# A change to a kernel

A Trainium2 kernel in Tile. Each change is traced through the code before it is run; then its result is given, and at the end why.

## The inputs

From the reference program:

~~~python
D_MODEL = 1024
BATCH = 1
SEQ = 1024
DEPTH = 2
GRID_W = 64
CTX_LEN = 256
HEAD_DIM = 64
RWKV_HEADS = 6
GQA_Q_HEADS = 6
GQA_KV_HEADS = 2
GQA_REP = GQA_Q_HEADS // GQA_KV_HEADS
NA_HEADS = 4
RWKV_W = RWKV_HEADS * HEAD_DIM
GQA_W = GQA_Q_HEADS * HEAD_DIM
GQA_KV_W = GQA_KV_HEADS * HEAD_DIM
NA_W = NA_HEADS * HEAD_DIM
D_MIX = RWKV_W + GQA_W + NA_W
DECAY_RANK = 32
ICLR_RANK = 32
RWKV_CONV_W = 3 * RWKV_W + 2 * DECAY_RANK + 2 * ICLR_RANK
RWKV_SPLIT = (RWKV_W, 2 * RWKV_W, 3 * RWKV_W, 3 * RWKV_W + 2 * DECAY_RANK)
_SPLIT_SIZES = (RWKV_CONV_W, RWKV_W, GQA_W, GQA_KV_W, GQA_KV_W, GQA_W, NA_W, NA_W, NA_W, NA_W)
D_IN = sum(_SPLIT_SIZES)
SPLIT_POINTS = tuple(int(s) for s in np.cumsum(_SPLIT_SIZES)[:-1])
Q_BLOCK = 128
NA_WIN_ROWS = 8
NA_WIN_COLS = 16
ROPE_THETA = 10000.0
DEEPNORM_ALPHA = (2 * DEPTH) ** 0.25
DEEPNORM_BETA = (8 * DEPTH) ** -0.25
LN_EPS = 1e-5
RMS_EPS = 1e-6
GN_EPS = 64e-5
kernel_name = 'hymba_style_rwkv7_gqa_natten_dit'
def setup_inputs(seed: int = 0) -> dict:
    key = jax.random.key(seed)
    ks = jax.random.split(key, 24)
    def n(k, shape):
        return jax.random.normal(k, shape, jnp.float32)
    inv_d = D_MODEL ** -0.5
    return {
        'x': n(ks[0], (BATCH, SEQ, D_MODEL)),
        'c': n(ks[1], (BATCH, D_MODEL)),
        'ctx': n(ks[2], (BATCH, CTX_LEN, D_MODEL)),
        'c_ctx': n(ks[3], (D_MODEL,)),
        'w_mod': n(ks[4], (DEPTH, D_MODEL, 3 * D_MODEL)) * (0.5 * inv_d),
        'b_mod': 0.01 * n(ks[5], (DEPTH, 3 * D_MODEL)),
        'w_in': n(ks[6], (DEPTH, D_MODEL, D_IN)) * inv_d,
        'w_out': n(ks[7], (DEPTH, D_MIX, D_MODEL)) * (DEEPNORM_BETA * D_MIX ** -0.5),
        'rwkv_conv': jnp.array([0.25, 0.5, 0.25], jnp.float32)[None, :, None]
                     + 0.05 * n(ks[8], (DEPTH, 3, RWKV_CONV_W)),
        'decay_w0': n(ks[9], (DEPTH, 2, RWKV_W)),
        'decay_w2': 0.1 * n(ks[10], (DEPTH, 2, DECAY_RANK, RWKV_W)),
        'iclr_a0': 0.5 * n(ks[11], (DEPTH, 2, RWKV_W)),
        'iclr_a2': 0.1 * n(ks[12], (DEPTH, 2, ICLR_RANK, RWKV_W)),
        'rwkv_k_k': 0.85 + 0.05 * n(ks[13], (DEPTH, RWKV_W)),
        'rwkv_k_a': 1.0 + 0.05 * n(ks[14], (DEPTH, RWKV_W)),
        'rwkv_r_k': 0.1 * n(ks[15], (DEPTH, RWKV_HEADS, HEAD_DIM)),
        'rwkv_gn_g': 1.0 + 0.05 * n(ks[16], (DEPTH, RWKV_W)),
        'rwkv_gn_b': 0.01 * n(ks[17], (DEPTH, RWKV_W)),
        'gqa_q_norm': 1.0 + 0.05 * n(ks[18], (DEPTH, HEAD_DIM)),
        'gqa_k_norm': 1.0 + 0.05 * n(ks[19], (DEPTH, HEAD_DIM)),
        'na_rpb': 0.1 * n(ks[20], (DEPTH, NA_HEADS, 2 * NA_WIN_ROWS - 1, 2 * NA_WIN_COLS - 1)),
        'ln_g': 1.0 + 0.05 * n(ks[21], (DEPTH, D_MODEL)),
        'ln_b': 0.01 * n(ks[22], (DEPTH, D_MODEL)),
    }
def setup_inputs(seed=0):
    import zlib
    import numpy as np
    out = dict(_drawn_inputs(seed))
    spreads = {}
    factors = {'ctx': 8.0,
     'c_ctx': 5.728,
     'b_mod': 8.0,
     'decay_w2': 8.0,
     'iclr_a0': 3.971,
     'iclr_a2': 4.967,
     'rwkv_k_k': 29.394,
     'rwkv_k_a': 8.0,
     'rwkv_r_k': 2.894,
     'rwkv_gn_g': 8.0,
     'rwkv_gn_b': 64.0,
     'gqa_q_norm': 8.0,
     'gqa_k_norm': 8.0,
     'na_rpb': 64.0,
     'ln_b': 3.888}
    for name, (base, spread) in spreads.items():
        noise = np.random.default_rng([zlib.crc32(name.encode()), seed]).standard_normal(out[name].shape)
        drawn = base * np.exp(spread * noise) if base else spread * noise
        out[name] = __import__('jax').numpy.asarray(drawn.astype(out[name].dtype))
    for name, factor in factors.items():
        out[name] = (out[name] * factor).astype(out[name].dtype)
    return out
~~~

## The kernel

This version passes the check below. Parts that the changes do not touch are left out, as marked.

~~~python
from contextlib import ExitStack
import numpy as np
import concourse.bass as bass
import concourse.tile as tile
from concourse import mybir
F32 = mybir.dt.float32
F32R = mybir.dt.float32r
AF = mybir.ActivationFunctionType
ALU = mybir.AluOpType
AX = mybir.AxisListType
PSUM = bass.MemoryType.PSUM
DRAM = bass.MemoryType.DRAM
# ... lines 13 to 15 left out
TL = 1024
DEPTH = 2
NM = 29
KT = 8
# ... lines 20 to 27 left out
M_R, M_K, M_V, M_DA, M_RG = (0, 1, 2), (3, 4, 5), (6, 7, 8), 9, (10, 11, 12)
# ... lines 29 to 32 left out
def body(tc, a):
    nc = tc.nc
# ... lines 35 to 51 stand in the diff
    for i, e in enumerate((64 * RMS_EPS, RMS_EPS, GN_EPS, LN_EPS / ALPHA ** 2)):
        nc.vector.memset(eps[:, i:i + 1], e)
    dp = const.tile([128, DEPTH, 16], F32, tag="dp", name="dp")
    for l in range(DEPTH):
        nc.vector.tensor_scalar(out=dp[:, l, 0:3], in0=pp[:, l, PC_KA:PC_KA + 3], scalar1=0.5, scalar2=None, op0=ALU.mult)
        nc.vector.tensor_scalar(out=dp[:, l, 3:6], in0=pp[:, l, PC_KA:PC_KA + 3], scalar1=-0.5, scalar2=1.0, op0=ALU.mult, op1=ALU.add)
        nc.vector.tensor_scalar(out=dp[:, l, 12:15], in0=pp[:, l, PC_KK:PC_KK + 3], scalar1=0.5, scalar2=None, op0=ALU.mult)
        nc.vector.tensor_scalar(out=dp[:, l, 6:12], in0=pp[:, l, PC_A0:PC_A0 + 6], scalar1=0.5, scalar2=None, op0=ALU.mult)
# ... lines 60 to 64 left out
    def mod_load(pool, l, g, k, **kw):
        wt = pool.tile([128, 1024], F32, tag="wm", name="wm", **kw)
        nc.sync.dma_start(out=wt, in_=a["wmod"][l, k, :, 1024 * g:1024 * g + 1024])
        return wt
    def mod_mul(pm, k, wt):
        for j in range(4):
            nc.tensor.matmul(out=pm[32 * j:32 * j + 2, 0:256], lhsT=silu[:, k, :], rhs=wt[:, 256 * j:256 * j + 256],
                             start=(k == 0), stop=(k == KT - 1), tile_position=(0, 32 * j))
    def mod_end(pm, new, rowp, l, g):
        rows = [rowp() for h in range(2)]
        for j in range(4):
            nc.scalar.copy(rows[j // 2][0:2, 256 * (j % 2):256 * (j % 2) + 256], pm[32 * j:32 * j + 2, 0:256])
        pt = new()[:, 0:16].rearrange("p (m j) -> p m j", j=2)
# ... lines 78 to 83 stand in the diff
            nc.vector.tensor_scalar(out=mo, in0=mo, scalar1=1.0, scalar2=None, op0=ALU.add)
    def mod_steps(groups, pool, psum, rowp, **kw):
        new = lambda: psum.tile([128, 512], F32, tag="pm", name="pm")
        todo = [(l, g, k) for l, g in groups for k in range(KT)]
        nxt = mod_load(pool, *todo[0], **kw)
        yield nxt
        for i, (l, g, k) in enumerate(todo):
            if k == 0:
                pm = new()
            wt, nxt = nxt, None
            mod_mul(pm, k, wt)
            if i + 1 < len(todo):
                nxt = mod_load(pool, *todo[i + 1], **kw)
# ... lines 97 to 102 stand in the diff
    q_d = dt_("q_d", [10, 64, T])
    k_d = dt_("k_d", [6, 64, T])
# ... lines 105 to 109 left out
    inv_d = dt_("inv_d", [2, 2, 128, 12, 32])
    yg_d = dt_("yg_d", [8, 128, T])
# ... lines 112 to 122 stand in the diff
        hhi = hp.tile([128, KT, T], F32R, tag="hhi", name="hhi")
        hlo = hp.tile([128, KT, T], F32R, tag="hlo", name="hlo")
        return s1, hhi, hlo
    def make_h(cf, hd, b, x, tmp, eng):
        s1, hhi, hlo = hd
        sl = slice(256 * b, 256 * b + 256)
        for k in range(KT):
            sc, sh = cf[k]
            nc.scalar.activation(out=hhi[:, k, sl], in_=x[:, k], func=AF.Identity, scale=sc, bias=sh)
            nc.vector.tensor_scalar(out=tmp[:, k], in0=x[:, k], scalar1=sc, scalar2=sh, op0=ALU.mult, op1=ALU.add)
        eng.tensor_tensor(out=hlo[:, :, sl], in0=tmp, in1=hhi[:, :, sl], op=ALU.subtract)
    def load_weights(l, wp, m):
        wf = wp.tile([128, KT, 128], F32, tag="wf", name="wf", bufs=1)
        nc.sync.dma_start(out=wf, in_=a["win"][l, m].rearrange("p (k c) -> p k c", k=KT))
        wh = wp.tile([128, KT, 128], F32R, tag="wh", name="wh")
        wl = wp.tile([128, KT, 128], F32R, tag="wl", name="wl")
# ... lines 139 to 149 stand in the diff
        sw, wp, wfirst = fw
        wps = [wp]
        s2 = ExitStack()
        sp = s2.enter_context(tc.tile_pool(name=f"s{l}", bufs=2, reuse_waits="tile"))
        lay.update(lowrank(l, const, s2.enter_context(tc.tile_pool(name=f"aw{l}", bufs=1, reuse_waits="tile"))))
        aw = lay["aw"]
        op_ = s1.enter_context(tc.tile_pool(name=f"o{l}", bufs=2, side="right", reuse_waits="tile"))
        pj = s1.enter_context(tc.tile_pool(name=f"pj{l}", bufs=3, space=PSUM, side="right"))
        sq_ = ExitStack()
        pq = sq_.enter_context(tc.tile_pool(name=f"pq{l}", bufs=4, space=PSUM))
        def load_w(m):
            return load_weights(l, wps[-1], m)
        def block(w, b, evac):
            wh, wl = w
# ... lines 164 to 288 left out
        sp = s3.enter_context(tc.tile_pool(name=f"t{l}", bufs=2, reuse_waits="tile"))
# ... lines 290 to 341 left out
        for g in range(4):
            wf = wps[-1].tile([128, 2, 384], F32, tag="wf", name="wf", bufs=1)
# ... lines 344 to 361 left out
        sw.close()
        sq_.close()
        mid()
        wps.append(s1.enter_context(tc.tile_pool(name=f"v{l}", bufs=2, side="right", reuse_waits="tile")))
        for i, m in enumerate(M_NK):
            n_proj(m, 1.0, pair(k_d, 1 + i), allb)
        for i, m in enumerate(M_NQ):
            n_proj(m, 0.125, pair(q_d, 3 + i), blks)
        for i, m in enumerate(M_AG + M_NG):
# ... lines 371 to 381 stand in the diff
                nc.gpsimd.tensor_copy(x[0:1, 0, 0:1], wt[0:1, 0:1])
                nc.sync.dma_start(out=x, in_=a["xT"][:, :, 256 * b:256 * b + 256])
# ... lines 384 to 389 stand in the diff
        with tc.tile_pool(name=f"lr{l}", bufs=2) as lp:
            for dst, src, w0 in ((zw, "w2", 1), (aw, "a2", 0)):
                for d in range(2):
# ... lines 393 to 396 left out
                    nc.vector.tensor_tensor(out=dst[d][32:64, :], in0=s[32:64, :], in1=dst[d][32:64, :], op=ALU.subtract)
# ... lines 398 to 411 left out
    def rwkv(l, lay):
        last = l == DEPTH - 1
        es = ExitStack()
        rp = es.enter_context(tc.tile_pool(name=f"rw{l}", bufs=1, reuse_waits="tile"))
# ... lines 416 to 426 stand in the diff
        msk = rp.tile([128, 2, 64], F32, tag="msk", name="msk")
        nc.sync.dma_start(out=msk, in_=a["msk"])
# ... lines 429 to 463 left out
                ps = pa.tile([128, 384], F32, tag="pp", name="psz")
# ... lines 465 to 470 left out
                cu = pa.tile([128, 3, 4, 32], F32, tag="pp", name="pcu")
# ... lines 472 to 489 left out
            ps = pa.tile([128, 4, 3, 32], F32, tag="pp", name="psl")
# ... lines 491 to 521 left out
        def wave_gram(w):
            for d in range(2):
                g, kb = prep[w]["g"][d], prep[w]["d"][d][0]
                nr = 64 if prep[w]["d"][d][2] is not None else 32
                for h in range(2):
                    js = slice(2 * h, 2 * h + 2)
                    gt = pa.tile([128, 2, 3, 64], F32, tag="pp", name="gt")
# ... lines 529 to 535 left out
                    kt = pa.tile([128, 3, 128], F32, tag="pp", name="kt")
# ... lines 537 to 547 left out
        def wave_inv(w):
            nn = r2.tile([128, 16, 16], F32, tag="nn", name="nn")
            nc.vector.tensor_copy(nn[0:64], lin[0:64].rearrange("p i t -> p t i"))
            nc.vector.tensor_copy(nn[64:128], lin[64:128])
            e = r2.tile([128, 16, 16], F32, tag="e", name="e")
            nc.gpsimd.memset(e, 0.0)
            nc.gpsimd.memset(e.rearrange("p i t -> p (i t)")[:, 0:256:17], 1.0)
            tmp_ = r2.tile([128, 64], F32, tag="tmp", name="tmp")
            for j in range(15):
                n = 15 - j
                tmp = tmp_[:, 0:n * (j + 1)].rearrange("p (n k) -> p n k", k=j + 1)
# ... lines 559 to 565 stand in the diff
                    q = QSA[d][p]
                    for b in range(2):
                        ln = 64 * d + 24 * (1 - p) + 12 * b
                        for ix, src in ((d, e), (1 - d, et)):
                            nc.sync.dma_start(
                                out=inv_d[w % 2, ix, q + 16 * b:q + 16 * b + 16, :, 16 * b:16 * b + 16].rearrange("i c t -> c i t"),
# ... lines 572 to 583 left out
                mg = pa.tile([128, 4, 3, 32], F32, tag="pp", name="mg")
# ... lines 585 to 665 left out
        def out_block(b, odd):
# ... lines 667 to 688 left out
            ps = pa.tile([128, 3, 128], F32, tag="pp", name="pso")
            for c in range(3):
                nc.tensor.transpose(ps[:, c], hv(yb)[:, 128 * c:128 * c + 128], ident)
            for c in range(3):
                nc.scalar.activation(out=y.rearrange("p (c e) v -> p c (e v)", e=2)[:, c], in_=ps[:, c], func=AF.Identity,
                                     scale=pp[:, l, PC_GG + c:PC_GG + c + 1], bias=pp[:, l, PC_GB + c:PC_GB + c + 1])
# ... lines 695 to 706 left out
        for w in range(NW):
# ... lines 708 to 712 left out
            for i, b in enumerate((w, 11 - w) if w > 5 else (0, 1) if w == 1 and not last else ()):
# ... lines 714 to 716 left out
        es.close()
    def attention(l):
        last = l == DEPTH - 1
        lo = TC if last else 0
        es = ExitStack()
# ... lines 722 to 729 stand in the diff
            sg_ = ap2.tile([128, T], F32, tag="stg", name="stg", bufs=1)
            for i in range(2):
                nc.sync.dma_start(out=sg_[64 * i:64 * i + 64, c0:], in_=src[:, c0:])
            return sg_
        def load_k(h):
            sg_ = dup(k_d[h])
            k1 = ap2.tile([128, T], F32R, tag="k1", name="k1")
            k2 = ap2.tile([65, T], F32R, tag="k2", name="k2")
            nc.scalar.copy(k1, sg_)
            nc.gpsimd.tensor_tensor(out=k2[0:64, :], in0=sg_[0:64, :], in1=k1[0:64, :], op=ALU.subtract)
            nc.vector.tensor_scalar(out=k2[64:65, :], in0=sg_[64:65, :], scalar1=0.0, scalar2=1.0, op0=ALU.mult, op1=ALU.add)
            return k1, k2
        def load_q(h):
            sg_ = dup(q_d[h], lo)
            q1 = ap2.tile([128, T], F32R, tag="q1", name="q1")
            q2 = ap2.tile([65, T], F32R, tag="q2", name="q2")
            nc.scalar.copy(q1[:, lo:], sg_[:, lo:])
            nc.scalar.copy(q2[0:64, lo:], q1[0:64, lo:])
            nc.gpsimd.tensor_tensor(out=q1[64:128, lo:], in0=sg_[64:128, lo:], in1=q1[64:128, lo:], op=ALU.subtract)
            return q1, q2
        def load_v(col):
            v = ap2.tile([128, 10, 64], F32, tag="v", name="v")
            nc.sync.dma_start(out=v, in_=v_d[:, :, col:col + 64].rearrange("j p c -> p j c"))
            return v
        def pair_max(q, k, jobs, nq, bias):
            nm = ap2.tile([128, 8], F32, tag="nm", name="nm")
            for i, (q0, kts, mps) in enumerate(jobs):
                for qt in range(nq // 128):
                    qc = q0 + 128 * qt
                    pcs = mps(qt)
                    mx = ap2.tile([128, 4], F32, tag="mx", name="mx", bufs=4)
                    for n_, (c0, o, bcol) in enumerate(pcs):
                        sp_ = pst.tile([128, 512], F32, tag="st", name="sm")
                        nc.tensor.matmul(out=sp_[:, :o], lhsT=q[0][:, qc:qc + 128], rhs=k[0][:, c0:c0 + o], start=True, stop=True)
# ... lines 764 to 771 stand in the diff
                        yield
            for i, (q0, kts, mps) in enumerate(jobs):
                mt = pst.tile([128, 512], F32, tag="st", name="mt")
                for qt in range(nq // 128):
# ... lines 776 to 783 stand in the diff
                nc.sync.dma_start(out=gt[64 * i:64 * i + 64, :nq], in_=gate_d[ct, cr:cr + 64, q0:q0 + nq])
            y = py.tile([128, 512], F32, tag="y", name="y")
            acc = [ap2.tile([128, 512], F32, tag=f"acc{i}", name=f"acc{i}") for i in range(2)]
            per = 512 // nq
            sums = [None, None]
            nk = max(len(j[1]) for j in jobs)
            todo = []
            def weigh():
                for i, kts, pt, f in todo:
# ... lines 793 to 796 left out
            for g in range(0, nk, per):
                new = []
                for i, (q0, ktiles, _) in enumerate(jobs):
# ... lines 800 to 803 left out
                    sp_ = pst.tile([128, 512], F32, tag="st", name="st")
                    for x_, (kc, bc) in enumerate(kts):
                        o = sp_[:, nq * x_:nq * x_ + nq]
                        nc.tensor.matmul(out=o, lhsT=k[0][:, kc:kc + 128], rhs=q[0][:, q0:q0 + nq], start=True, stop=False)
                        nc.tensor.matmul(out=o, lhsT=k[1][0:65, kc:kc + 128], rhs=q[1][0:65, q0:q0 + nq], start=False, stop=True)
                    pt = ap2.tile([128, 512], F32, tag=f"pt{i}", name=f"pt{i}", bufs=3)
                    b0 = kts[0][1]
                    if b0 is None:
                        nc.scalar.activation(out=pt[:, :w], in_=sp_[:, :w], func=AF.Exp)
                    else:
                        in1 = bias[1][:, b0:b0 + 4 * 64 + 2 * 64 * (len(kts) - 1)]
# ... lines 815 to 821 stand in the diff
                        eng.tensor_tensor(out=acc[i][:, :w], in0=sums[i][:, :w], in1=pt[:, :w], op=ALU.add)
                        sums[i] = acc[i]
                    new.append((i, kts, pt, g))
                weigh()
                todo.extend(new)
                yield
            weigh()
            ls = pst.tile([128, 512], F32, tag="st", name="ls")
            for i, (q0, ktiles, _) in enumerate(jobs):
                m = min(per, len(ktiles))
                for x_ in range(m):
                    nc.tensor.matmul(out=ls[64 * i:64 * i + 64, :nq], lhsT=onec, rhs=sums[i][:, nq * x_:nq * x_ + nq],
# ... lines 834 to 848 stand in the diff
        all_k = [(c, None) for c in range(0, T, 128)]
        all_m = lambda qt: [(0, 512, None), (512, 512, None), (1024, 256, None)]
        def na_job(m):
            r0, r1 = ((0, 8), (0, 12), (4, 16), (8, 16))[m]
            inner = m in (1, 2)
            kts = [(TC + 64 * kr, 64 * (4 * m - kr + 6) + (14 * 64 if inner else 0)) for kr in range(r1 - 2, r0 - 1, -2)]
            def mp(qt):
                m2 = 2 * m + qt
                if m2 < 2 or m2 > 5:
                    rr = 0 if m2 < 2 else 8
                    return [(TC + 64 * rr, 512, 64 * (rr - 2 * m2 + 6)), (0, TC, None)]
                rr = 2 * m2 - 4
# ... lines 861 to 888 stand in the diff
            npc = 0
            if nxt is not None:
                q, k, v, jobs, nq, och, bias = nxt
                mg = pair_max(q, k, jobs, nq, bias)
                npc = sum(len(j[2](t)) for j in jobs for t in range(nq // 128)) + 2
            if cur is not None:
                q, k, v, jobs, nq, och, bias = cur
# ... lines 896 to 905 stand in the diff
            if mg is not None:
                for _ in mg:
                    pass
            cur = nxt
            if cur is None:
# ... lines 911 to 916 stand in the diff
        w0 = est.enter_context(tc.tile_pool(name=f"of{l}", bufs=4, reuse_waits="tile"))
        wh, wl = [], []
        for m in range(8):
            wf = w0.tile([128, KT, 128], F32, tag="wf", name="wf")
            nc.sync.dma_start(out=wf, in_=a["wout"][l, m].rearrange("p (k c) -> p k c", k=KT))
# ... lines 922 to 928 stand in the diff
        last = l == DEPTH - 1
        w1, wh, wl = ow
        n = 256
        NY = 10
        def fetch(b, ys, ks):
            t0 = 256 * b
            for k in ks:
                yf = w3.tile([128, n], F32, tag="yf", name="yf", bufs=2)
                nc.sync.dma_start(out=yf, in_=yg_d[k, :, t0:t0 + n])
                yh = w3.tile([128, n], F32R, tag="yh", name="yh", bufs=NY)
                yl = w3.tile([128, n], F32R, tag="yl", name="yl", bufs=NY)
                nc.scalar.copy(yh, yf)
                nc.gpsimd.tensor_tensor(out=yl, in0=yf, in1=yh, op=ALU.subtract)
# ... lines 942 to 950 stand in the diff
        nc.vector.tensor_scalar(out=gm, in0=mods[l][:, 16:24, :], scalar1=0.5 / ALPHA, scalar2=None, op0=ALU.mult)
        ones = w2.tile([128, 128], F32, tag="ones", name="ones", bufs=1)
# ... lines 953 to 965 stand in the diff
            for m in range(4 * i, 4 * i + 4):
                nc.vector.scalar_tensor_tensor(out=s[:, m], in0=ps[m % 4][:, :n], scalar=gm[:, m, j:j + 1], in1=s[:, m], op0=ALU.mult, op1=ALU.add)
        if not last:
            gb = w2.tile([128, 2, KT, 2], F32, tag="gb", name="gb", bufs=1)
            lg, lb = (pp[:, l, c:c + KT].unsqueeze(2).to_broadcast([128, KT, 2]) for c in (PC_LG, PC_LB))
# ... lines 971 to 973 left out
            nc.vector.tensor_tensor(out=gb[:, 1], in0=gb[:, 1], in1=sh, op=ALU.add)
        def norm(b, s):
# ... lines 976 to 983 left out
            pm = pl.tile([128, 2, n], F32, tag="pl", name="pm")
# ... lines 985 to 1005 left out
        for x_, b in enumerate(order):
            s = w2.tile([128, KT, n], F32, tag="s", name="s", bufs=3)
            nc.sync.dma_start(out=s, in_=x_src[:, :, 256 * b:256 * b + n])
            nxt = order[x_ + 1] if x_ + 1 < len(order) else None
            yn = []
            for k, ps in enumerate(half(0, ys)):
                if k == 3:
# ... lines 1013 to 1028 stand in the diff
            ys = yn
        so.close()
        fw = None if last else first_weights(l + 1)
        for _ in nm:
            pass
# ... lines 1034 to 1041 stand in the diff
        attention(l)
# ... lines 1043 to 1053 stand in the diff
def arrays(inp):
    f = np.ascontiguousarray
    x, ctx = np.asarray(inp["x"])[0], np.asarray(inp["ctx"])[0]
# ... lines 1057 to 1059 left out
    cc = np.stack([np.asarray(inp["c"])[0], np.asarray(inp["c_ctx"])], 1)
    o["c_col"] = f(cc.reshape(KT, 128, 2).transpose(1, 0, 2))
# ... lines 1062 to 1064 left out
    perm = np.concatenate([np.r_[0:16, 32:48, 16:32, 48:64] + 64 * h for h in range(6)])
# ... lines 1066 to 1070 left out
    inv = (np.float32(10000.0) ** (-np.arange(16, dtype=np.float32) / np.float32(16))).astype(np.float32)
# ... lines 1072 to 1078 left out
    o["wout"] = f(np.asarray(inp["w_out"]).reshape(DEPTH, KT, 128, 8, 128).transpose(0, 3, 2, 1, 4).reshape(DEPTH, 8, 128, 1024))
    def cols(z):
        return np.asarray(z).reshape(DEPTH, -1, 128).transpose(0, 2, 1)
    cv = np.asarray(inp["rwkv_conv"])
    dup = lambda z: np.concatenate([np.asarray(z)] * 2, -1)
# ... lines 1084 to 1090 stand in the diff
    same = (i // 32) == (j // 32)
    o["tri"] = f(np.stack([same & (i <= j), same & (i >= j)], 1).astype(np.float32))
    ii, t = np.mgrid[0:32, 0:32]
    fw = np.concatenate([ii < t, ii <= t], 1)
    bw = np.concatenate([ii > t, ii >= t], 1)
    o["msk"] = f(np.stack([np.tile(fw, (4, 1)), np.tile(bw, (4, 1))], 1).astype(np.float32))
    of, ob = (ii >= 16) & (t < 16), (ii < 16) & (t >= 16)
# ... lines 1098 to 1131 left out
~~~

## The check

Each version is built for the chip and then run in the instruction-level simulator with its race detector on. The run must end, and the outputs must be finite and agree with the reference within bounds. A version can fail by a data race, a semaphore race, a deadlock, NaN or inf, wrong values, a read of memory that it has not written, or a refusal by the build. The simulator fills memory that was never written with NaN and refuses most reads of bytes that still belong to an earlier tile. Tile gives a tile its slot at its first write; tiles of one tag take their slots in the order in which the code first writes them, while other ready work may be reordered; a deadlock over slots is found when the kernel is built.

## Change 1, to the kernel above

~~~diff
--- before.py
+++ after.py
@@ -35,17 +35,17 @@
     st = ExitStack()
     const = st.enter_context(tc.tile_pool(name="const", bufs=1))
     dram = st.enter_context(tc.tile_pool(name="dram", bufs=1, space=DRAM))
-    def cload(name, shape):
+    def cload(name, shape, eng):
         t = const.tile(shape, F32, tag="c_" + name, name="c_" + name)
-        nc.sync.dma_start(out=t, in_=a[name])
+        eng.dma_start(out=t, in_=a[name])
         return t
-    silu = cload("c_col", [128, KT, 2])
-    ident = cload("ident", [128, 128])
-    bones = cload("bones", [128, 128])
+    silu = cload("c_col", [128, KT, 2], nc.sync)
+    ident = cload("ident", [128, 128], nc.gpsimd)
+    bones = cload("bones", [128, 128], nc.gpsimd)
     pp = const.tile([128, DEPTH, NPC], F32, tag="pp", name="pp")
-    nc.sync.dma_start(out=pp, in_=a["pp"].rearrange("l p n -> p l n"))
+    nc.gpsimd.dma_start(out=pp, in_=a["pp"].rearrange("l p n -> p l n"))
     bmod = const.tile([128, DEPTH, 24], F32, tag="bmod", name="bmod")
-    nc.sync.dma_start(out=bmod, in_=a["bmod"].rearrange("l p n -> p l n"))
+    nc.gpsimd.dma_start(out=bmod, in_=a["bmod"].rearrange("l p n -> p l n"))
     nhalf = const.tile([128, 1], F32, tag="nhalf", name="nhalf")
     nc.vector.memset(nhalf, -0.5)
     eps = const.tile([128, 4], F32, tag="eps", name="eps")
@@ -78,6 +78,8 @@
         for m in range(8):
             c = 128 * (m % 4)
             nc.tensor.matmul(out=pt[:, m, :], lhsT=rows[m // 4][0:2, c:c + 128], rhs=ident[0:2, 0:2], start=True, stop=True)
+        mod_out(pt, l, g)
+    def mod_out(pt, l, g):
         mo = mods[l][:, 8 * g:8 * g + 8, :]
         nc.vector.tensor_tensor(out=mo, in0=pt, in1=bmod[:, l, 8 * g:8 * g + 8].unsqueeze(2).to_broadcast([128, 8, 2]), op=ALU.add)
         if g == 1:
@@ -97,6 +99,33 @@
             if k == KT - 1:
                 mod_end(pm, new, rowp, l, g)
             yield nxt
+    def mod_spread(groups, pool, psum):
+        todo = [(l, g, k) for l, g in groups for k in range(KT)]
+        acc = pool.tile([128, 256], F32, tag="am", name="am")
+        silu32 = pool.tile([128, KT, 32], F32, tag="silu32", name="silu32")
+        nc.gpsimd.memset(silu32, 0.0)
+        nc.gpsimd.tensor_copy(silu32[:, :, 0:2], silu)
+        nxt = mod_load(pool, *todo[0])
+        yield
+        for i, (l, g, k) in enumerate(todo):
+            pm = psum.tile([128, 512], F32, tag="st", name="pmod")
+            for j in range(4):
+                nc.tensor.matmul(out=pm[32 * j:32 * j + 32, 0:256], lhsT=silu32[:, k, :], rhs=nxt[:, 256 * j:256 * j + 256],
+                                 start=True, stop=True, tile_position=(0, 32 * j))
+            if k == 0:
+                nc.vector.tensor_copy(acc, pm[:, 0:256])
+            else:
+                nc.vector.tensor_tensor(out=acc, in0=acc, in1=pm[:, 0:256], op=ALU.add)
+            if i + 1 < len(todo):
+                nxt = mod_load(pool, *todo[i + 1])
+            yield
+            if k == KT - 1:
+                pt = psum.tile([128, 512], F32, tag="st", name="pt")[:, 0:16].rearrange("p (m j) -> p m j", j=2)
+                for m in range(8):
+                    q, c = 32 * (m // 2), 128 * (m % 2)
+                    nc.tensor.matmul(out=pt[:, m, :], lhsT=acc[:, c:c + 128], rhs=ident[:, q:q + 2], start=True, stop=True)
+                mod_out(pt, l, g)
+                yield
     def dt_(name, shape, dt=F32):
         return dram.tile(shape, dt, tag=name, name=name)
     gate_d = dt_("gate_d", [8, 128, T])
@@ -112,11 +141,6 @@
     x2_d = dt_("x2_d", [128, KT, T])
     y_d = dt_("y_d", [2, T, 384])
     zs_d = dt_("zs_d", [2, 98, T], F32R)
-    with tc.tile_pool(name="zt", bufs=1) as ztp:
-        zt = ztp.tile([128, 384], F32, tag="zt", name="zt")
-        nc.gpsimd.memset(zt, 0.0)
-        for i in range(4):
-            nc.sync.dma_start(out=inv_d[i // 2, i % 2].rearrange("p c t -> p (c t)"), in_=zt)
     def open_h(l):
         s1 = ExitStack()
         hp = s1.enter_context(tc.tile_pool(name=f"h{l}", bufs=1, side="right", reuse_waits="tile"))
@@ -139,11 +163,14 @@
         nc.scalar.copy(wh, wf)
         nc.gpsimd.tensor_tensor(out=wl, in0=wf, in1=wh, op=ALU.subtract)
         return wh, wl
-    def first_weights(l):
+    def first_weights(l, later=False):
         sw = ExitStack()
         wp = sw.enter_context(tc.tile_pool(name=f"w{l}", bufs=2, reuse_waits="tile"))
+        load = lambda: [load_weights(l, wp, m) for m in (M_DA, M_K[0])]
+        if later:
+            return sw, wp, load
         with tc.high_priority(offset=200):
-            return sw, wp, [load_weights(l, wp, m) for m in (M_DA, M_K[0])]
+            return sw, wp, load()
     def layer_proj(l, hd, fw, lay, mid):
         last = l == DEPTH - 1
         s1, hhi, hlo = hd
@@ -371,11 +398,13 @@
             g_proj(m, gate_d[3 + i], blks)
         s1.close()
     def h_first(hd):
+        sw, wp, load = first_weights(0, later=True)
         with ExitStack() as es:
-            wp = es.enter_context(tc.tile_pool(name="wm", bufs=16, reuse_waits="tile"))
+            wq = es.enter_context(tc.tile_pool(name="wm", bufs=10, reuse_waits="tile"))
             xp = es.enter_context(tc.tile_pool(name="xs", bufs=4, reuse_waits="tile"))
             pm = es.enter_context(tc.tile_pool(name="pm", bufs=2, space=PSUM))
-            wts = list(mod_steps(((0, 1), (0, 0)), wp, pm, lambda: xp.tile([128, 512], F32, tag="ro", name="ro", bufs=2)))
+            wts = list(mod_steps(((0, 1), (0, 0)), wq, pm, lambda: xp.tile([128, 512], F32, tag="ro", name="ro", bufs=2)))
+            w = load()
             for b in range(5):
                 x = xp.tile([128, KT, 256], F32, tag="x", name="x")
                 wt = wts[(9, 11, 13, 15, 15)[b]]
@@ -384,6 +413,7 @@
                 tmp = xp.tile([128, KT, 256], F32, tag="xm", name="xm", bufs=2)
                 j = 1 if b == 0 else 0
                 make_h([(mods[0][:, 8 + k, j:j + 1], mods[0][:, k, j:j + 1]) for k in range(KT)], hd, b, x, tmp, (nc.vector, nc.gpsimd)[b % 2])
+        return sw, wp, w
     def lowrank(l, pool, apool):
         zw = [pool.tile([98, 384], F32R, tag=f"zw{d}", name=f"zw{d}") for d in range(2)]
         aw = [apool.tile([96, 384], F32R, tag=f"aw{d}", name=f"aw{d}") for d in range(2)]
@@ -416,11 +446,10 @@
         r2 = es.enter_context(tc.tile_pool(name=f"rx{l}", bufs=1, reuse_waits="tile"))
         pb = es.enter_context(tc.tile_pool(name=f"pb{l}", bufs=1, space=PSUM))
         pa = es.enter_context(tc.tile_pool(name=f"pa{l}", bufs=2, space=PSUM))
-        chs = pb.tile([128, 512], F32, tag="ch", name="ch")
-        rs = sa = chs[:, 0:192].rearrange("p (c v) -> p c v", c=3)
-        zt_ = pb.tile([128, 512], F32, tag="z", name="z")
-        z = zt_[:, 0:384].rearrange("p (d c v) -> p d c v", d=2, c=3)
-        y = zt_[:, 0:192].rearrange("p (c v) -> p c v", c=3)
+        bank = pb.tile([128, 512], F32, tag="ch", name="ch")
+        rs = sa = bank[:, 0:192].rearrange("p (c v) -> p c v", c=3)
+        z = bank[:, 0:384].rearrange("p (d c v) -> p d c v", d=2, c=3)
+        y = bank[:, 320:512].rearrange("p (c v) -> p c v", c=3)
         zw = lay["zw"]
         tri = rp.tile([128, 2, 128], F32, tag="tri", name="tri")
         nc.sync.dma_start(out=tri, in_=a["tri"])
@@ -559,7 +588,7 @@
                 nc.vector.tensor_tensor(out=tmp, in0=nn[:, j + 1:, j:j + 1].to_broadcast([128, n, j + 1]),
                                         in1=e[:, j:j + 1, :j + 1].to_broadcast([128, n, j + 1]), op=ALU.mult)
                 nc.vector.tensor_tensor(out=e[:, j + 1:, :j + 1], in0=e[:, j + 1:, :j + 1], in1=tmp, op=ALU.subtract)
-            et = r2.tile([128, 16, 16], F32, tag="et", name="et")
+            et = r2.tile([128, 16, 16], F32, tag="nn", name="et")
             nc.vector.tensor_copy(et, e.rearrange("p i t -> p t i"))
             for d in range(2):
                 for p in range(2):
@@ -722,8 +751,10 @@
         kw = dict(side="right", reuse_waits="tile")
         ap1 = es.enter_context(tc.tile_pool(name=f"at{l}", bufs=1, **kw))
         ap2 = es.enter_context(tc.tile_pool(name=f"au{l}", bufs=2, **kw))
-        pst = es.enter_context(tc.tile_pool(name=f"pst{l}", bufs=3, space=PSUM, side="right"))
+        pst = es.enter_context(tc.tile_pool(name=f"pst{l}", bufs=4, space=PSUM, side="right"))
         py = es.enter_context(tc.tile_pool(name=f"py{l}", bufs=1, space=PSUM, side="right"))
+        wn = es.enter_context(tc.tile_pool(name=f"wn{l}", bufs=1, **kw))
+        ms = mod_spread(((1, 2),) if last else ((0, 2), (1, 1), (1, 0)), wn, pst)
         onec = ap1.tile([128, 64], F32, tag="onec", name="onec")
         nc.vector.memset(onec, 1.0)
         def dup(src, c0=0):
@@ -764,8 +795,7 @@
                         if bcol is None:
                             nc.vector.tensor_reduce(out=mx[:, n_:n_ + 1], in_=sp_[:, :o], op=ALU.max, axis=AX.X)
                         else:
-                            jk = ap2.tile([128, 512], F32, tag="jk", name="jk", bufs=1)
-                            nc.vector.tensor_tensor_reduce(out=jk[:, :o], in0=sp_[:, :o], in1=bias[0][:, bcol:bcol + o], scale=1.0, scalar=-3.0e38,
+                            nc.vector.tensor_tensor_reduce(out=sp_[:, :o], in0=sp_[:, :o], in1=bias[0][:, bcol:bcol + o], scale=1.0, scalar=-3.0e38,
                                                            op0=ALU.add, op1=ALU.max, accum_out=mx[:, n_:n_ + 1])
                         if n_ == len(pcs) - 1:
                             nc.vector.tensor_reduce(out=nm[:, 4 * i + qt:4 * i + qt + 1], in_=mx[:, :len(pcs)], op=ALU.max, axis=AX.X, negate=True)
@@ -776,8 +806,7 @@
                     nc.tensor.matmul(out=mt[64:65, 128 * qt:128 * qt + 128], lhsT=nm[:, 4 * i + qt:4 * i + qt + 1], rhs=ident, start=True, stop=True, tile_position=(0, 64))
                 nc.scalar.copy(q[1][64:65, q0:q0 + nq], mt[64:65, :nq])
                 yield
-        def pair_main(q, k, v, jobs, nq, och, bias):
-            rl = ap2.tile([128, 512], F32, tag="rl", name="rl", bufs=1)
+        def pair_main(q, k, v, jobs, nq, och, bias, end):
             gt = ap2.tile([128, 512], F32, tag="gt", name="gtl")
             ct, cr = divmod(och, 128)
             for i, (q0, _, _) in enumerate(jobs):
@@ -815,7 +844,7 @@
                         in1 = bass.AP(tensor=in1.tensor, offset=in1.offset, ap=[in1.ap[0], [128, len(kts)], [1, 256]])
                         nc.vector.tensor_tensor(out=pt[:, :w].rearrange("p (a b) -> p a b", b=256), in0=sp_[:, :w].rearrange("p (a b) -> p a b", b=256), in1=in1, op=ALU.add)
                         nc.scalar.activation(out=pt[:, :w], in_=pt[:, :w], func=AF.Exp)
-                    eng = nc.vector if i else nc.gpsimd
+                    eng = nc.vector if i or end else nc.gpsimd
                     if g == 0:
                         sums[i] = pt
                     else:
@@ -834,15 +863,30 @@
                                      start=(x_ == 0), stop=(x_ == m - 1), tile_position=(0, 64 * i))
             ys = ap2.tile([128, 512], F32, tag="ys", name="ys", bufs=1)
             nc.scalar.copy(ys[:, :nq], y[:, :nq])
+            rl = ap2.tile([128, 512], F32, tag="rl", name="rl", bufs=1)
             nc.scalar.copy(rl[:, :nq], ls[:, :nq])
-            def inv(c):
-                nc.vector.reciprocal(rl[:, c:c + 128], rl[:, c:c + 128])
-            def fin():
-                nc.gpsimd.tensor_tensor(out=ys[:, :nq], in0=ys[:, :nq], in1=gt[:, :nq], op=ALU.mult)
-                nc.gpsimd.tensor_tensor(out=gt[:, :nq], in0=ys[:, :nq], in1=rl[:, :nq], op=ALU.mult)
+            nx = nq // 128
+            rt = []
+            def inv():
+                tp = pst.tile([128, 4, 128], F32, tag="st", name="tp")
+                for x_ in range(nx):
+                    nc.tensor.transpose(tp[:, x_, :], rl[:, 128 * x_:128 * x_ + 128], ident)
+                rc = ap2.tile([128, 4, 2], F32, tag="rc", name="rc")
+                nc.vector.reciprocal(rc[:, :nx, :], tp[:, :nx, 0:128:64])
+                rb = ap2.tile([128, 4, 2, 64], F32, tag="rl", name="rb", bufs=1)
+                nc.scalar.copy(rb[:, :nx], rc[:, :nx, :].unsqueeze(3).to_broadcast([128, nx, 2, 64]))
+                rt.append(rb)
+            def spread():
+                rb = rt.pop()
+                tb = pst.tile([128, 4, 128], F32, tag="st", name="tb")
+                for x_ in range(nx):
+                    nc.tensor.transpose(tb[:, x_, :], rb[:, x_].rearrange("p i c -> p (i c)"), ident)
+                nc.vector.tensor_tensor(out=gt[:, :nq], in0=ys[:, :nq], in1=tb[:, :nx, :].rearrange("p x q -> p (x q)"), op=ALU.mult)
                 for i, (q0, _, _) in enumerate(jobs):
                     nc.sync.dma_start(out=yg_d[ct, cr:cr + 64, q0:q0 + nq], in_=gt[64 * i:64 * i + 64, :nq])
-            tail.extend([lambda c=c: inv(c) for c in range(0, nq, 128)] + [fin])
+            def gate():
+                nc.gpsimd.tensor_tensor(out=ys[:, :nq], in0=ys[:, :nq], in1=gt[:, :nq], op=ALU.mult)
+            tail.extend([gate, inv, spread])
             yield
         ctx_k = [(0, None), (128, None)]
         ctx_jobs = [(128 * i, ctx_k, lambda qt: [(0, TC, None)]) for i in range(2)]
@@ -861,28 +905,34 @@
                 return [(TC + 64 * rr, 512, 14 * 64), (TC + 64 * rr + 512, 64, 22 * 64), (0, TC, None)]
             return TC + 256 * m, kts + ctx_k, mp
         def heads():
-            for h in range(6):
-                if h % 3 == 0:
-                    k, v = load_k(h // 3), load_v(64 * (h // 3))
+            for part in ("0123GH", "0123GH")[l]:
+                if part in "GH":
+                    yield from gqa_heads("GH".index(part))
+                else:
+                    yield from na_head("0123".index(part))
+        def gqa_heads(g):
+            k, v = load_k(g), load_v(64 * g)
+            for h in range(3 * g, 3 * g + 3):
                 q = load_q(h)
                 och = 384 + 64 * h
                 if not last:
                     yield q, k, v, ctx_jobs, 128, och, None
                 yield q, k, v, [(TC + 512 * b, all_k, all_m) for b in range(2)], 512, och, None
-            for h in range(4):
-                k, v, q = load_k(2 + h), load_v(128 + 64 * h), load_q(6 + h)
-                bs = ap2.tile([128, 23 * 64], F32, tag="bs", name="bs", bufs=1)
-                nc.sync.dma_start(out=bs, in_=a["bs"][l, h])
-                bt = ap2.tile([128, 28 * 64], F32, tag="bt", name="bt")
-                nc.sync.dma_start(out=bt, in_=a["bt"][l, h])
-                och = 768 + 64 * h
-                if not last:
-                    yield q, k, v, ctx_jobs, 128, och, None
-                for ms in ((0, 3), (1, 2)):
-                    yield q, k, v, [na_job(m) for m in ms], 256, och, (bs, bt)
+        def na_head(h):
+            k, v, q = load_k(2 + h), load_v(128 + 64 * h), load_q(6 + h)
+            bs = ap2.tile([128, 23 * 64], F32, tag="bs", name="bs", bufs=1)
+            nc.sync.dma_start(out=bs, in_=a["bs"][l, h])
+            bt = ap2.tile([128, 28 * 64], F32, tag="bt", name="bt")
+            nc.sync.dma_start(out=bt, in_=a["bt"][l, h])
+            och = 768 + 64 * h
+            if not last:
+                yield q, k, v, ctx_jobs, 128, och, None
+            for ms in ((0, 3), (1, 2)):
+                yield q, k, v, [na_job(m) for m in ms], 256, och, (bs, bt)
         cur = None
         tail = []
         hs = heads()
+        n_it = 0
         while True:
             nxt = next(hs, None)
             mg = None
@@ -896,10 +946,13 @@
                 nit = -(-max(len(j[1]) for j in jobs) // (512 // nq)) + 1
                 done = 0
                 old, tail[:] = tail[:], []
-                for i, _ in enumerate(pair_main(*cur)):
-                    for f in old[:1 if i + 1 < nit else None]:
+                for i, _ in enumerate(pair_main(*cur, nxt is None)):
+                    for f in old[:1 if i + 2 < nit else None]:
                         f()
                         old.pop(0)
+                    n_it += 1
+                    if n_it >= 20 and n_it % 3 == 0:
+                        next(ms, None)
                     while mg is not None and done < npc * (i + 1) // nit:
                         next(mg, None)
                         done += 1
@@ -911,6 +964,8 @@
                 break
         for f in tail:
             f()
+        for _ in ms:
+            pass
         es.close()
     def out_weights(l, es, est):
         w1 = es.enter_context(tc.tile_pool(name=f"ow{l}", bufs=1, reuse_waits="tile"))
@@ -922,7 +977,7 @@
             wh.append(w1.tile([128, KT, 128], F32R, tag=f"wh{m}", name="wh"))
             wl.append(w1.tile([128, KT, 128], F32R, tag=f"wl{m}", name="wl"))
             nc.scalar.copy(wh[m], wf)
-            nc.gpsimd.tensor_tensor(out=wl[m], in0=wf, in1=wh[m], op=ALU.subtract)
+            nc.vector.tensor_tensor(out=wl[m], in0=wf, in1=wh[m], op=ALU.subtract)
         return w1, wh, wl
     def out_proj(l, so, ow, x_src, x_dst, hd):
         es = ExitStack()
@@ -942,9 +997,10 @@
                 ys.append((yh, yl))
         w2 = es.enter_context(tc.tile_pool(name=f"ox{l}", bufs=2, side="right", reuse_waits="tile"))
         w3 = es.enter_context(tc.tile_pool(name=f"oy{l}", bufs=2, side="right", reuse_waits="tile"))
+        kord = (0, 1, 2, 3, 4, 6, 7, 5)
         order = [1, 4, 2, 3] + ([] if last else [0])
         ys = []
-        fetch(order[0], ys, range(KT))
+        fetch(order[0], ys, kord)
         pl = es.enter_context(tc.tile_pool(name=f"ol{l}", bufs=1, space=PSUM))
         pj = es.enter_context(tc.tile_pool(name=f"oj{l}", bufs=7, space=PSUM))
         gm = w2.tile([128, KT, 2], F32, tag="gm", name="gm", bufs=1)
@@ -953,13 +1009,13 @@
         nc.vector.memset(ones, 1.0)
         def half(i, ys):
             ps = [pj.tile([128, 512], F32, tag="pj", name="pj") for m in range(4)]
-            for k in range(KT):
-                yh, yl = ys[k]
+            for x_, k in enumerate(kord):
+                yh, yl = ys[x_]
                 for m in range(4 * i, 4 * i + 4):
                     p_ = ps[m % 4][:, :n]
-                    nc.tensor.matmul(out=p_, lhsT=wh[m][:, k], rhs=yh, start=(k == 0), stop=False)
+                    nc.tensor.matmul(out=p_, lhsT=wh[m][:, k], rhs=yh, start=(x_ == 0), stop=False)
                     nc.tensor.matmul(out=p_, lhsT=wh[m][:, k], rhs=yl, start=False, stop=False)
-                    nc.tensor.matmul(out=p_, lhsT=wl[m][:, k], rhs=yh, start=False, stop=(k == KT - 1))
+                    nc.tensor.matmul(out=p_, lhsT=wl[m][:, k], rhs=yh, start=False, stop=(x_ == KT - 1))
                 yield ps
         def add(b, i, ps, s):
             j = 1 if b == 0 else 0
@@ -1013,16 +1069,16 @@
                     next(nm, None)
             add(b, 0, ps, s)
             if nxt is not None:
-                fetch(nxt, yn, range(0, NY - KT))
+                fetch(nxt, yn, kord[0:NY - KT])
             for k, ps in enumerate(half(1, ys)):
                 if k == 4:
                     next(nm, None)
                 elif k == 3 and nxt is not None:
-                    fetch(nxt, yn, range(NY - KT, NY - KT + 2))
+                    fetch(nxt, yn, kord[NY - KT:NY - KT + 2])
                 elif k == 5 and nxt is not None:
-                    fetch(nxt, yn, range(NY - KT + 2, NY - KT + 4))
+                    fetch(nxt, yn, kord[NY - KT + 2:NY - KT + 4])
                 elif k == 7 and nxt is not None:
-                    fetch(nxt, yn, range(NY - KT + 4, KT))
+                    fetch(nxt, yn, kord[NY - KT + 4:KT])
             add(b, 1, ps, s)
             nm = norm(b, s)
             next(nm)
@@ -1034,8 +1090,12 @@
         es.close()
         return fw
     hd = open_h(0)
-    h_first(hd)
-    fw = first_weights(0)
+    fw = h_first(hd)
+    with tc.tile_pool(name="zt", bufs=1) as ztp:
+        zt = ztp.tile([128, 384], F32, tag="zt", name="zt")
+        nc.gpsimd.memset(zt, 0.0)
+        for i in range(4):
+            nc.gpsimd.dma_start(out=inv_d[i // 2, i % 2].rearrange("p c t -> p (c t)"), in_=zt)
     for l in range(DEPTH):
         lay = {}
         layer_proj(l, hd, fw, lay, lambda: rwkv(l, lay))
@@ -1043,11 +1103,6 @@
         so = ExitStack()
         with ExitStack() as es:
             ow = out_weights(l, so, es)
-            if l == 0:
-                wp = es.enter_context(tc.tile_pool(name="wn", bufs=3, reuse_waits="tile"))
-                pm = es.enter_context(tc.tile_pool(name="pn", bufs=2, space=PSUM))
-                for _ in mod_steps(((0, 2), (1, 1), (1, 0), (1, 2)), wp, pm, lambda: wp.tile([128, 512], F32, tag="ro", name="ro", bufs=1)):
-                    pass
         hd = None if l == DEPTH - 1 else open_h(l + 1)
         fw = out_proj(l, so, ow, a["xT"] if l == 0 else x2_d, x2_d if l == 0 else a["out"], hd)
     st.close()
@@ -1084,7 +1139,7 @@
     o["pp"] = f(np.concatenate(
         [cols(cv[:, i]) for i in range(3)]
         + [cols(inp[n]) for n in ("rwkv_k_k", "rwkv_k_a", "rwkv_r_k", "rwkv_gn_g", "rwkv_gn_b", "iclr_a0")]
-        + [cols(dup(np.asarray(inp[n])[:, perm[:64]])) for n in ("gqa_q_norm", "gqa_k_norm")] + [ cols(inp["ln_g"]), cols(inp["ln_b"])], -1))
+        + [cols(dup(np.asarray(inp[n])[:, perm[:64]])) for n in ("gqa_q_norm", "gqa_k_norm")] + [cols(inp["ln_g"]), cols(inp["ln_b"])], -1))
     o["ident"] = np.eye(128, dtype=np.float32)
     o["bones"] = np.kron(np.eye(2, dtype=np.float32), np.ones((64, 64), np.float32))
     i, j = np.mgrid[0:128, 0:128]
~~~

### Trace

1. The hunks in order.
   - `cload` takes an engine; the `ident`, `bones`, `pp` and `bmod` loads move to the gpsimd queue.
   - `mod_out` is split out of `mod_end`.
   - New `mod_spread` uses tags `am`, `silu32`, `wm`, and PSUM tag `st`.
   - The `zt` zero fill of `inv_d` moves after `h_first`, on gpsimd DMA.
   - `first_weights` gains `later`. In `h_first`, `wm` goes from 16 to 10 buffers and the weights are loaded inside.
   - rwkv: `rs`/`sa`, `z` and `y` share one bank, with `y` at 320:512. `et` takes tag `nn`.
   - Attention: `pst` 3 to 4, new pool `wn`, `jk` removed, the reciprocal done through transposes (`tp`, `rc`, `rb` on tag `rl`, `tb`), a new tail, neighbourhood heads first.
   - `out_weights` subtracts on vector; `out_proj` follows `kord`; the old `wn`/`pn` block is removed.

2. Constants. Do readers of `ident`, `pp` and `bmod` still follow their writes? Each is a `const` tile written by one DMA, and Tile derives the semaphore from the tile access whichever queue issues. Every printed `cload` call passes `eng`; lines 60 to 64 are left out.

3. `mod_spread`, k = 0. `silu32` is zeroed whole, then columns 0:2 are copied from `silu`. Four matmuls have K=128, M=32, N=256 and write `pm[32*j:32*j+32, 0:256]` at column tile 32j. All 128 partitions of 0:256 are written, so `tensor_copy(acc, pm[:, 0:256])` reads nothing unwritten. Each `start=True` clears only its own quadrant, and nothing accumulates in PSUM.
   - k = 1 and k = 7: `acc` adds one PSUM operand and one SBUF operand, which is legal on vector.
   - `wm` has one slot. `nxt = mod_load(...)` for i+1 follows the four matmuls that read tile i, so its release is already in the code. At the last i no load is made.

4. Is the read-out right? `pt[:, m, :]` = `acc[:, c:c+128].T @ ident[:, q:q+2]`, which gives acc[q+j, c+p]. For m = 5, q = 64 and c = 128: row group 2 holds channels 512 to 767, and column 128 is channel 640 = 128·5. For m = 7: q = 96, c = 128, channel 896. Rows other than q and q+1 are finite zeros, so the zero products stay finite. The next group overwrites `acc` at its k = 0, after these reads.

5. Are the mods ready for their readers? Layer 0 runs (0,2), (1,1), (1,0), and layer 1 runs (1,2). `gm` reads `mods[l][:, 16:24]`, group 2 of its own layer; the layer 0 `gb` reads layer 1's groups. `for _ in ms: pass` drains the generator before `es.close()`, hence before `out_proj`. The name `ms` also occurs as a loop variable, but `for ms in ((0, 3), (1, 2))` is inside `na_head`, where it is local.

6. `h_first`. `wts` indices 9, 11, 13, 15, 15 with 10 slots: 16 tiles exist, and tiles 10 to 15 replace 0 to 5. Tiles 6 to 15 stay resident, so the `tensor_copy` from `wt[0:1, 0:1]` of tile 9 reads its own bytes.
   - Pool `w0` opens before `es` and outlives it, so nesting holds. `wm` frees 24 KiB; `w0` takes wf 4 + wh 8 + wl 8 = 20 KiB. No growth.
   - The return order `sw, wp, w` matches `sw, wp, wfirst = fw`.

7. `inv_d` fill. It now precedes `layer_proj`, hence every rwkv write to `inv_d`. DRAM tile tracking orders the later sync DMAs after the gpsimd ones. All four [128, 384] parts are filled.

8. `et` on tag `nn`, one slot. Its first write follows the loop, whose last trip is j = 14, the last printed read of `nn`; it copies from `e`, another tag. The next wave's `nn` follows the DMAs out of `et`. No cycle.

9. The shared rwkv bank. `z` 0:384 covers `rs`/`sa` 0:192, and overlaps `y` at 320:384. Could a live value be overwritten?
   - `z` and `y` already lay over each other in 0:192 of one tile before, so those two could never be live together in a passing version.
   - The new pair is `rs` with `z`. A matmul needs SBUF operands, so if `z` is computed from `sa`, the latter must be copied out first; but that is an inference.
   - `y` and `rs` stay disjoint in columns. The Trainium skill's PSUM page says a starting matmul clears the written bits of the whole bank over its quadrants, so an open accumulation of one while another starts would give wrong sums.
   - The lines that issue these matmuls are left out, so whether groups interleave cannot be settled. Tile serialises engine accesses to one tile in one bank, so a collision is not the concern; order of liveness is. This stays open.

10. Attention tail. `rl` and `rb` share one slot. Does `rb` precede the last read of `rl`? In `inv`, the transposes read `rl`, `rc` follows, then `rb` is written: its need is met by earlier instructions.
    - Next pair's `rl` must come after `spread`, which reads `rb`. `pair_main` yields ceil(nk/per)+1 times. Context pairs: nk = 2, per = 4, nit = 2; at i = 0, `i + 2 < nit` is false, so gate, inv and spread all run.
    - Window (0,3): nk = 6, per = 2, nit = 4; i = 0 gate, i = 1 inv, i = 2 the rest.
    - Full: nit = 11, done at i = 2.
    - In each case the yield at nit−2 is before `rl = ap2.tile(...)`, and also before the next write to one-slot `ys`. The final tail runs while `pst` is open. No slot cycle.

11. Values of the tail. `ls` holds job 0's sums in partitions 0:64 and job 1's in 64:128. `tp[:, :nx, 0:128:64]` takes one of each per query; `rb` repeats each 64 times; the second transpose restores [128, q]. `gate` multiplies `ys` by `gt` on gpsimd, both in SBUF; `spread` takes `ys` from SBUF and `tb` from PSUM. The Trainium skill's PSUM page allows one PSUM tensor input on vector. `gt` has two slots and its DMA out is issued before the third tile.

12. PSUM `st` with 4 slots: `pmod`, `pt`, `tp`, `tb`, `sp_`, `ls` and `mt` each get writers and readers within one step, so no tile waits for a later one of the tag. `pst` + `py` is 5 banks. The in-place `tensor_tensor_reduce` writes fp32 to the very addresses it reads, and only `accum_out` is used later.

13. Heads order. `bs` has one slot: its reader `pair_max` is exhausted before the generator advances to the next head. `bt`, `q1` and `k1` have two, for current and next. Channel offsets are unchanged.
    - `wn` adds wm 4 + am 1 + silu32 1 KiB, less `jk` 2: small growth.

14. `out_proj`. `kord` is a permutation of 0 to 7; fetch slices 0:2, 2:4, 4:6, 6:8 append in that order, and `half` pairs `ys[x_]` with `wh[m][:, k]`. `start` and `stop` follow `x_`. Slots are released in fetch order. Index 5 comes last, matching the last query heads.

15. Weighing. No printed line gives a failure. The riskiest new access is the shared bank of `rs` and `z`, whose users are unprinted; the one closed most firmly is `rb` on tag `rl`, by `old[:1 if i + 2 < nit else None]`. The forecast is a pass; should it fail, wrong values from the merged bank come first.

Verdict before the run: it passes the check (chance of passing: 77 in 100).

### Result

The version passed the check.

## Why change 1 passed

A near version failed with a data race:

~~~text
PsumBankConflict: PSUM bank conflict (core 0): PE WRITE(pt_12222) and the earlier PE WRITE(pt_12222) both use PSUM bank 6, partitions 0-31, and nothing orders them: the earlier instruction is PE instruction #6947 and engine PE is only synchronized with PE instructions through #6938. PSUM collision: two Tensor Engine matmuls from different row tiles (stationary operands at SBUF partitions 0 and 32, tiling mode 32x128) write the same PSUM bank quadrant (partitions 0-127 and 0-127) without ordering. The PE array runs different row tiles of one tiling mode concurrently; on trn2 this is NRT error 1004 (PSUM_COLLISION) at 4 or more fp32 columns per matmul and silently wrong sums at 1-2 columns.
[cut]
~~~

From that version to this one (the hunks that bear on the fault; 12 others are left out):

~~~diff
--- before.py
+++ after.py
@@ -124,6 +124,5 @@
                 for m in range(8):
                     q, c = 32 * (m // 2), 128 * (m % 2)
-                    nc.tensor.matmul(out=pt[:, m, :], lhsT=acc[q:q + 32, c:c + 128], rhs=ident[q:q + 32, q:q + 2],
-                                     start=True, stop=True, tile_position=(q, 0))
+                    nc.tensor.matmul(out=pt[:, m, :], lhsT=acc[:, c:c + 128], rhs=ident[:, q:q + 2], start=True, stop=True)
                 mod_out(pt, l, g)
                 yield
~~~

The likeliest place to break was the read-out at the end of `mod_spread`: eight matmuls write two columns each into one PSUM tile `pt`. The near version used `acc[q:q + 32, c:c + 128]` with `tile_position=(q, 0)`, so q = 0, 32, 64, 96 made four row tiles writing all 128 partitions of one bank. Its message reports two PE writes to `pt_12222`, stationary operands at partitions 0 and 32, mode 32x128, nothing ordering them. It does not print m; likely m = 1 (q = 0) and m = 2 (q = 32).

The rule is in the message and on the Trainium skill's PSUM page: different row tiles of one tiling mode may not write one bank quadrant at the same time. Same-engine queue order is not enough. At two columns, the message says, a chip gives silently wrong sums.

This version takes `acc[:, c:c + 128]` against `ident[:, q:q + 2]`: all 128 rows, no row tiling. The selection stays right because `ident[:, q:q + 2]` has ones only at rows q and q + 1, and the other `acc` rows are finite: the first two rows of each of the other 32-row groups hold finite sums, and the rest are zero because `nc.gpsimd.memset(silu32, 0.0)` makes columns 2 to 31 of each `silu32` slice zero. The matmuls into `pm` use `tile_position=(0, 32 * j)`, which are column tiles in different quadrants.

The trace in hindsight. Step 4 came nearest: its full-row selection is right, but its "Rows other than q and q+1 are finite zeros" is false, since the first two rows of the other 32-row groups hold sums; that they are finite is enough. Neither it nor step 3 asked whether the eight writes into one `pt` bank use different row tiles, and step 15 did not name `pt`.

Step 9 is false in "those two could never be live together". Before, `y` covered 0:192 of `z`'s 0:384, so only those columns were shared; 320:384, where they overlap now, was new. Its matmul lines are left out, and it left the point open; the pass settles it for the simulator, not for a chip. Its "Tile serialises engine accesses to one tile in one bank, so a collision is not the concern" is also false for two TensorE writes, which get queue order only; the near version's failure is such a collision.

Step 5's claim that `gb` reads layer 1's groups rests on left-out lines. The yield counts 2, 4 and 11 and the slot counts of step 6 recount correctly.

To carry over. When several matmuls fill one PSUM tile from partition slices of the stationary operand, check whether their row positions differ: different row tiles of one tiling mode into one bank quadrant need ordering beyond the queue, while a full 128-row contraction with a zeroed selector avoids row tiling.
